# A change to a kernel

A Trainium2 kernel in raw Bass. Each change is traced through the code before it is run; then its result is given, and at the end why.

## The inputs

From the reference program:

~~~python
D_MODEL = 1024
BATCH = 1
SEQ = 1024
DEPTH = 1
CHUNK = 64
Q_BLOCK = 128
D_MIX = D_MODEL
SB_WIDTH = D_MIX // 2
SB_HEAD_DIM = 64
SB_HEADS = SB_WIDTH // SB_HEAD_DIM
GLA_WIDTH = D_MIX - SB_WIDTH
GLA_HEADS = 4
GLA_VAL_DIM = GLA_WIDTH // GLA_HEADS
GLA_KEY_DIM = GLA_VAL_DIM // 2
GLA_QK_WIDTH = GLA_HEADS * GLA_KEY_DIM
GLA_GATE_RANK = 16
GLA_GATE_TAU = 16.0
IN_SIZES = (SB_WIDTH, SB_WIDTH, SB_WIDTH, GLA_QK_WIDTH, GLA_QK_WIDTH, GLA_WIDTH, GLA_WIDTH, GLA_GATE_RANK)
IN_DIM = sum(IN_SIZES)
N_GROUPS = 4
EXPERTS_PER_GROUP = 8
N_EXPERTS = N_GROUPS * EXPERTS_PER_GROUP
TOP_K = 2
D_EXPERT = D_MODEL // 2
EXPERT_BLOCK = 128
EPS = 1e-6
kernel_name = 'hymba_sb_gla_hiermoe_block'
_drawn_inputs = setup_inputs
def setup_inputs(seed: int = 0) -> dict:
    key = jax.random.key(seed)
    ks = jax.random.split(key, 18)
    f = jnp.float32
    def nrm(k, shape, scale):
        return jax.random.normal(k, shape, f) * scale
    def gain(k, shape):
        return 1.0 + 0.02 * jax.random.normal(k, shape, f)
    L = DEPTH
    return {
        'x': jax.random.normal(ks[0], (BATCH, SEQ, D_MODEL), f),
        'attn_norm_g': gain(ks[1], (L, D_MODEL)),
        'w_in': nrm(ks[2], (L, D_MODEL, IN_DIM), D_MODEL ** -0.5),
        'sb_q_norm_g': gain(ks[3], (L, SB_HEAD_DIM)),
        'sb_k_norm_g': gain(ks[4], (L, SB_HEAD_DIM)),
        'sb_out_norm_g': gain(ks[5], (L, SB_HEADS, SB_HEAD_DIM)),
        'gla_gate_w2': nrm(ks[6], (L, GLA_GATE_RANK, GLA_QK_WIDTH), GLA_GATE_RANK ** -0.5),
        'gla_gate_b': nrm(ks[7], (L, GLA_QK_WIDTH), 0.1),
        'gla_out_norm_g': gain(ks[8], (L, GLA_VAL_DIM)),
        'w_out': nrm(ks[9], (L, D_MIX, D_MODEL), D_MIX ** -0.5),
        'ffn_norm_g': gain(ks[10], (L, D_MODEL)),
        'router_group_w': nrm(ks[11], (L, D_MODEL, N_GROUPS), D_MODEL ** -0.5),
        'router_group_b': nrm(ks[12], (L, N_GROUPS), 0.01),
        'router_expert_w': nrm(ks[13], (L, D_MODEL, N_EXPERTS), D_MODEL ** -0.5),
        'router_expert_b': nrm(ks[14], (L, N_EXPERTS), 0.01),
        'expert_w_gate': nrm(ks[15], (L, N_EXPERTS, D_MODEL, D_EXPERT), D_MODEL ** -0.5),
        'expert_w_up': nrm(ks[16], (L, N_EXPERTS, D_MODEL, D_EXPERT), D_MODEL ** -0.5),
        'expert_w_down': nrm(ks[17], (L, N_EXPERTS, D_EXPERT, D_MODEL), D_EXPERT ** -0.5),
    }
def setup_inputs(seed=0):
    import zlib
    import numpy as np
    out = dict(_drawn_inputs(seed))
    spreads = {}
    factors = {'sb_q_norm_g': 3.906,
     'sb_k_norm_g': 5.407,
     'gla_out_norm_g': 9.402,
     'router_group_b': 11.655,
     'router_expert_b': 16.17,
     'sb_out_norm_g': 4.951,
     'ffn_norm_g': 3.273}
    for name, (base, spread) in spreads.items():
        noise = np.random.default_rng([zlib.crc32(name.encode()), seed]).standard_normal(out[name].shape)
        drawn = base * np.exp(spread * noise) if base else spread * noise
        out[name] = __import__('jax').numpy.asarray(drawn.astype(out[name].dtype))
    for name, factor in factors.items():
        out[name] = (out[name] * factor).astype(out[name].dtype)
    return out
~~~

## The kernel

This version passes the check below. Parts that the changes do not touch are left out, as marked.

~~~python
import numpy as np
import concourse.bass as bass
from concourse import mybir
from contextlib import ExitStack
P = 128
D = 1024
T = 1024
TILES = T // P
KT = D // P
HALF = 512
SB_HEADS, SB_DIM = 8, 64
PAIRS = SB_HEADS // 2
GLA_HEADS, GLA_K, GLA_V = 4, 64, 128
# ... lines 14 to 18 left out
FF = 512
FT = FF // P
# ... lines 21 to 31 left out
SPLIT = 6
WIN_RAW, WIN_RING = 4, 6
# ... lines 34 to 39 left out
def hybrid_block_kernel(nc, x, attn_norm_g, w_in, sb_q_norm_g, sb_k_norm_g, sb_out_norm_g, gla_gate_w2,
# ... lines 41 to 45 left out
    ADD, SUB, MUL = ALU.add, ALU.subtract, ALU.mult
# ... lines 47 to 61 left out
    with ctx:
        def const(name, shape, dt=fp32):
            return ctx.enter_context(nc.sbuf_tensor(name, shape, dt))
        def sem(name):
            return ctx.enter_context(nc.semaphore(name))
        ident = const("ident", [P, P])
# ... lines 68 to 71 left out
        before = const("before", [P, P], bf16)
# ... lines 73 to 121 left out
        KB = 1024
# ... lines 123 to 125 left out
        def at(name, offset, shape, dt=fp32):
# ... lines 127 to 168 left out
        v_row = [at("v_row0", R3 + 8 * KB, [P, D]), at("v_row1", R1 + 96 * KB, [P, D])]
# ... lines 170 to 176 left out
        M = R1 + 96 * KB
        y_row = at("y_row", M, [P, D])
        xb = at("xb", M + 4 * KB, [P, D])
        xb_h = at("xb_h", M + 8 * KB, [P, KT, P], f32r)
        xb_l = at("xb_l", M + 12 * KB, [P, KT, P], f32r)
        silu = at("silu", M + 16 * KB, [P, FF])
        act_row = at("act_row", M + 18 * KB, [P, FF])
# ... lines 184 to 195 left out
        hot = [nxt(f"hot{i}", P) for i in range(2)]
# ... lines 197 to 201 left out
        banks = ctx.enter_context(nc.psum_tensor("banks", [P, 8, HALF], fp32))
        bank = [banks[:, i, :] for i in range(8)]
# ... lines 204 to 225 left out
        o_squared, o_mean, o_out, sb_rstd, sb_normed = (sem("o_squared"), sem("o_mean"), sem("o_out"), sem("sb_rstd"),
                                                        sem("sb_normed"))
        z_in = [sem(f"z_loaded{i}") for i in range(2)]
        z_h_ready, z_l_ready, fill_done = sem("z_h_ready"), sem("z_l_ready"), sem("fill_done")
# ... lines 230 to 235 stand in the diff
        g_turned, g_mixed, g_mixh, g_mixl = sem("g_turned"), sem("g_mixed"), sem("g_mixh"), sem("g_mixl")
        sb_turned, sb_mixh, sb_mixl = sem("sb_turned"), sem("sb_mixh"), sem("sb_mixl")
        raw_in = [sem(f"raw_loaded{i}") for i in range(RAW + 2)]
        hx = [sem(f"h_x_loaded{i}") for i in range(2)]
        gain2_in = sem("gain2_in")
        wo_done, h_ready, h_square, h_mean, h_rstd, v_ready = (sem("wo_done"), sem("h_ready"), sem("h_square"),
# ... lines 242 to 254 left out
        rows_in, idx_ready, x_turned, xh_ready, xl_ready = (sem("rows_in"), sem("idx_ready"), sem("x_turned"),
                                                            sem("xh_ready"), sem("xl_ready"))
        silu_done, act_done = sem("silu_done"), sem("act_done")
# ... lines 258 to 269 left out
        NZ = len(steps_z)
        ROW_END = {u["row"]: n for n, u in enumerate(steps_z) if u["last"]}
        TILE_END = {ROW_END[PAIRS * i + PAIRS - 1]: i for i in range(TILES)}
        FILL_UNITS = 12
# ... lines 274 to 276 left out
        for n in range(NZ):
# ... lines 278 to 284 left out
                filled = upto
        assert filled == FILL_STEPS
        FILL_LAST = fill_end[FILL_UNITS - 1]
# ... lines 288 to 294 stand in the diff
            return tile[:, 0:2 * n].rearrange("p (k n) -> p k n", n=n)
        def win_loads(m):
            return sum(2 if GROUPS[q // 4] == "gk" else 1 for q in range(m % WIN_RAW, m + 1, WIN_RAW))
        def win_splits(n):
            c, t = divmod(n, TILES)
            if c + 1 < len(GROUPS):
                return {2: [4 * c + 4], 4: [4 * c + 5], 6: [4 * c + 6, 4 * c + 7]}.get(t, [])
            return []
        def kq_index(n):
            return {"k": n, "q": n - UNITS + 2 * TILES}.get(GROUPS[n // TILES])
        def raw_slot(m):
            if m in (12, 13):
                return RAW + m - 12
            return (m + 4) % RAW if m < 12 else (m + 2) % RAW
        def raw_count(m):
            return sum(raw_slot(k) == raw_slot(m) for k in range(m + 1))
        block = ctx.enter_context(nc.Block())
        @block.sync
        def _(sp_e):
# ... lines 314 to 328 left out
            for r in range(2):
                half = slice(SB_DIM * r, SB_DIM * (r + 1))
                sp_e.dma_start(q_gain[half, :], sb_q_norm_g.rearrange("a d -> d a"),
                               allow_slow_non_contiguous=True).then_inc(kq_gain_in, 16)
                sp_e.dma_start(k_gain[half, :], sb_k_norm_g.rearrange("a d -> d a"),
# ... lines 334 to 382 left out
            sp_e.wait_ge(a_done, NZ)
# ... lines 384 to 392 left out
            sp_e.wait_ge(pv_done, NZ)
            sp_e.wait_ge(gate_stored, 16 * 2 * GLA_HEADS)
            sp_e.wait_ge(wo_l_ready, 4)
            for t in range(TILES):
                sp_e.wait_ge(v_ready, t + 1)
                sp_e.dma_start(out_t[t], h_row[t % 2][:, :]).then_inc(h_stored[t % 2], 16)
                sp_e.dma_start(v_dram[P * t:P * (t + 1), :], v_row[t % 2][:, :]).then_inc(v_stored[t % 2], 16)
# ... lines 400 to 409 left out
            for m in range(10, 22):
                i, j = (m + 2) // 6, (m + 2) % 6
                if m == 12:
                    sp_e.wait_ge(x_turned, 1)
# ... lines 414 to 449 left out
        def _(pool):
# ... lines 451 to 486 left out
            for t in range(1, TILES):
                pool.wait_ge(square_done, t + 1)
                nc.gpsimd.tensor_tensor(x_in[t][:, :], x_in[t][:, :], gain1[:, :], MUL).then_inc(x_gained, 1)
# ... lines 490 to 498 left out
            nc.gpsimd.tensor_tensor(router_w[:, :, :], router_w[:, :, :], router_gain[:, :].rearrange("p (k a) -> p k a", a=1).broadcast_to(
                [P, KT, LOGITS]), MUL).then_inc(prepared, 1)
# ... lines 501 to 504 left out
            def load_gv(t):
                if t >= 2:
                    pool.wait_ge(g_kv, 2 * t - 2)
# ... lines 508 to 513 left out
            def norm_sb(t):
                pool.wait_ge(sb_rstd, 1 if t < TILES - 1 else 2)
                rows = o_sb[:, t, :].rearrange("p (h n) -> p h n", n=SB_DIM)
                nc.gpsimd.tensor_tensor(rows, rows, o_rs[:, t, :].rearrange("p (h a) -> p h a", a=1).broadcast_to(
                    [P, SB_HEADS, SB_DIM]), MUL).then_inc(sb_normed, 1)
# ... lines 519 to 526 left out
            pool.wait_ge(qk_done, NZ)
# ... lines 528 to 562 left out
            nc.gpsimd.dma_start(xb[:, :], own_dram[0:P, :]).then_inc(rows_in, 16)
# ... lines 564 to 571 left out
            pool.wait_ge(x_turned, 1)
            nc.gpsimd.dma_start(xb[:, :], own_dram[P:2 * P, :]).then_inc(rows_in, 16)
# ... lines 574 to 600 left out
            def rows(i):
                nc.gpsimd.tensor_copy(scatter_row[:, :], table[:, bass.ds(i, 1), :].rearrange("p a c -> p (a c)")).then_inc(row_ready, 1)
            def scatter(i):
                def move(n):
                    pool.indirect_dma_start(out=out_rows, out_offset=bass.IndirectOffsetOnAxis(ap=scatter_row[0:n, 0:1], axis=0),
                                            in_=y_row[0:n, :], in_offset=None, bounds_check=T - 1, oob_is_err=False,
                                            compute_op=ADD).then_inc(y_added, 16)
                by_size(i, move)
            pool.wait_ge(control_ready, 1)
            pool.wait_ge(x_turned, 2)
# ... lines 611 to 616 left out
            pool.wait_ge(x_turned, 3)
# ... lines 618 to 646 left out
        def _(pe):
            mm = nc.tensor.matmul
            def three(ps, lh, ll, rh, rl, start, stop):
                mm(ps, lh, rh, start=start, stop=False)
                mm(ps, lh, rl, start=False, stop=False)
                return mm(ps, ll, rh, start=False, stop=stop)
            def turn_u(t):
# ... lines 654 to 657 left out
                rows = u_row[t % 2][:, :].rearrange("p (d k) -> p k d", k=KT)
# ... lines 659 to 662 left out
            def unit(n):
# ... lines 664 to 673 left out
                for k in range(KT):
# ... lines 675 to 677 left out
                    wh, wl = win_view(win_h[m % WIN_RING], m), win_view(win_l[m % WIN_RING], m)
# ... lines 679 to 691 left out
            def after_unit(n):
# ... lines 693 to 695 left out
                if 0 <= t < TILES:
# ... lines 697 to 699 left out
                    nc.tensor.transpose(bank[7][0:RANK, HALF - P:HALF], glr_s[:, t % 2, :], ident[:, :]).then_inc(glr_turned, 1)
                t, r = divmod(n - 2 * TILES, 2)
                if 0 <= t < TILES and r == 0:
# ... lines 703 to 707 left out
                    mm(bank[7][:, 0:256], glr_t[:, P * t:P * t + P], gate_w2[:, :], start=True, stop=True).then_inc(g_logit, 1)
# ... lines 709 to 724 left out
            def fill(n, pos):
                for s in fill_plan.get((n, pos), ()):
# ... lines 727 to 736 left out
                    last = three(bank[7], z_h[b % 2][:, k, :], z_l[b % 2][:, k, :], u_h[:, k, tok], u_l[:, k, tok],
# ... lines 738 to 740 left out
            def scores(n):
# ... lines 742 to 746 left out
                for h in range(2):
                    row = slice(64 * h, 64 * h + 64)
                    last = mm(z[h], q_t[row, u["i"], u["pair"], :], k_t[row, u["pair"], u["lo"]:u["lo"] + u["w"]],
                              start=True, stop=True)
                if u["top"]:
                    for h in range(2):
                        last = mm(z[h][:, u["w"] - P:u["w"]], ident_b[:, :], causal_neg[:, :], start=False, stop=True,
                                  skip_group_check=True)
                last.then_inc(qk_done, 1)
            def turn_a(n):
# ... lines 757 to 762 left out
                for h in range(2):
                    for j in range(u["w"] // P):
                        last = nc.tensor.transpose(bank[4 + h][:, P * j:P * j + P], beta[n % 3][:, h, P * j:P * j + P],
                                                   ident[:, :])
                last.then_inc(a_turned_sb, 1)
            def values(n):
# ... lines 769 to 772 left out
                if first:
                    if u["i"] == TILES - 1:
                        pe.wait_ge(gate_ready, 2 * GLA_HEADS)
                    elif u["i"]:
# ... lines 777 to 779 left out
                for h in range(2):
                    hd = 2 * u["pair"] + h
                    for j in range(u["w"] // P):
                        last = mm(o_bank[:, SB_DIM * hd:SB_DIM * (hd + 1)], prob[n % 2][:, h, P * j:P * j + P],
                                  v_s[:, u["lo"] // P + j, SB_DIM * hd:SB_DIM * (hd + 1)], start=first and h == 0 and j == 0,
                                  stop=True, skip_group_check=True)
# ... lines 786 to 804 stand in the diff
            def read_state(t, c):
                n = 2 * t + c
                pe.wait_ge(g_state, n + 1)
# ... lines 808 to 811 left out
                for p in range(2):
                    last = mm(bank[6][64 * c:64 * c + 64, 256 * p:256 * p + 256],
                              gq_t[:, p, CHUNK * n:CHUNK * n + CHUNK], state[n % 3][:, p, :], start=True, stop=True)
                last.then_inc(g_o, 1)
# ... lines 816 to 822 stand in the diff
                    scores(n)
                if n == 1:
                    turn_kq(UNITS - 1)
                fill(n, 0)
                if 2 <= n < NZ + 2:
# ... lines 828 to 831 left out
                if n in GLA_EARLY:
                    GLA_EARLY[n]()
            def turn_gla(t):
# ... lines 835 to 839 left out
                for h in range(GLA_HEADS):
                    last = nc.tensor.transpose(bank[5][:, P * h:P * h + P], go_n[:, P * h:P * h + P], ident[:, :])
                last.then_inc(g_turned, 1)
            def turn_sb(t):
# ... lines 844 to 848 left out
                for p in range(PAIRS):
                    last = nc.tensor.transpose(bank[4][:, P * p:P * p + P], o_sb[:, t, P * p:P * p + P], ident[:, :])
                last.then_inc(sb_turned, 1)
            def turn_h(t):
                pe.wait_ge(h_ready, t + 1)
# ... lines 854 to 857 left out
                rows = h_row[t % 2][:, :].rearrange("p (d k) -> p k d", k=KT)
                for k in range(KT):
                    last = nc.tensor.transpose(bank[4 + k // 4][:, P * (k % 4):P * (k % 4 + 1)], rows[:, k, :],
                                               ident[:, :])
                last.then_inc(v_turned, 1)
            def route(t):
# ... lines 864 to 866 left out
                for k in range(KT):
                    last = mm(bank[5][:, 0:LOGITS], v_t[:, k, :], router_w[:, k, :], start=k == 0, stop=k == KT - 1)
                last.then_inc(logit_done, 1)
            def rank_tile(t):
# ... lines 871 to 874 left out
                for b in range(t + 1):
                    last = mm(bank[7][:, 256:256 + EXPERTS], (before if b == t else ones_b)[:, :], chosen_any[:, b, :],
                              start=b == 0, stop=b == t)
                last.then_inc(ranked, 1)
            def count():
                pe.wait_ge(dest_ready, 2 * TILES)
                for b in range(TILES):
                    last = mm(bank[7][:, 0:EXPERTS], ones_b[:, :], chosen_any[:, b, :], start=b == 0, stop=b == TILES - 1)
# ... lines 883 to 885 left out
            keys_values(1, 0)
            for t in range(TILES):
                pe.wait_ge(sb_mixl, t + 1)
                if t >= 2:
                    pe.wait_ge(h_ready, t - 1)
                for k in range(KT):
# ... lines 892 to 895 left out
                    for half in range(2):
                        col = slice(HALF * half, HALF * half + HALF)
                        last = three(bank[2 * (t % 2) + half], mix_h[t % 2][:, k, :], mix_l[t % 2][:, k, :],
# ... lines 899 to 903 left out
                    if t == 0 and k == 1:
                        keys_values(1, 1)
                    if k == (0 if t else 2) and t + 1 < TILES:
                        read_states(t + 1)
                    if k == 1 and t >= 1:
                        turn_h(t - 1)
                    if k == (2 if t else 3) and t + 2 < TILES:
                        keys_values(t + 2, 0)
# ... lines 912 to 915 left out
                    if k == 4 and t + 2 < TILES:
                        keys_values(t + 2, 1)
                    if k == 5 and t + 1 < TILES:
                        turn_gla(t + 1)
                    if k == 6 and t == TILES - 1:
# ... lines 921 to 962 stand in the diff
                pe.wait_ge(act_done, i + 1)
                rows = act_row[:, :].rearrange("p (f k) -> p k f", k=FT)
                for k in range(FT):
                    last = nc.tensor.transpose(bank[4][:, P * k:P * k + P], rows[:, k, :], ident[:, :])
                last.then_inc(a_turned, 1)
            def down(i, m0, first=False):
# ... lines 969 to 973 left out
                for j in range(2):
                    pe.wait_ge(ew_l_ready, count + j + 1)
                    wh = ew_h[(slot0 + j) % SPLIT][:, :].rearrange("p (k n) -> p k n", n=D)
                    wl = ew_l[(slot0 + j) % SPLIT][:, :].rearrange("p (k n) -> p k n", n=D)
                    for kk in range(2):
                        k = 2 * j + kk
                        for half in range(2):
                            col = slice(HALF * half, HALF * half + HALF)
                            last = three(bank[5 + half][:, :], a_h[:, k, :], a_l[:, k, :], wh[:, kk, col], wl[:, kk, col],
# ... lines 983 to 1003 left out
        def _(act):
# ... lines 1005 to 1014 left out
            def split_win(m):
# ... lines 1016 to 1023 left out
                A(win_h[m % WIN_RING][:, 0:n], win_raw[m % WIN_RAW][:, 0:n], ACT.Copy).then_inc(win_h_ready, 1)
# ... lines 1025 to 1044 left out
            def kq_evict(n):
# ... lines 1046 to 1050 left out
                if q < TILES:
                    A(k_t[:, :, P * t:P * t + P], src, ACT.Copy, scale=kq_gain[:, :]).then_inc(kq_out, 1)
                else:
                    A(q_t[:, t, :, :], src, ACT.Copy).then_inc(kq_out, 1)
# ... lines 1055 to 1060 left out
            def drain(n):
# ... lines 1062 to 1066 left out
                elif GROUPS[c] == "gk":
# ... lines 1068 to 1070 left out
                    A(glr_s[:, t % 2, :], src[:, 256:256 + RANK], ACT.Copy).then_inc(unit_out, 1)
                elif GROUPS[c] == "v":
                    A(v_s[:, t, :], src, ACT.Copy).then_inc(unit_out, 1)
                else:
                    if t >= 2:
                        act.wait_ge(gv_stored[t % 2], 16 * (t // 2))
                    A(gv_out[t % 2][:, :], src, ACT.Copy).then_inc(unit_out, 1)
# ... lines 1078 to 1094 left out
                if 0 <= t < TILES:
# ... lines 1096 to 1098 left out
                    A(glr_t[0:RANK, P * t:P * t + P], bank[7][0:RANK, HALF - P:HALF], ACT.Copy).then_inc(glr_out, 1)
# ... lines 1100 to 1110 left out
            def split_z(b):
# ... lines 1112 to 1114 left out
                A(z_h[b % 2][:, :, :], z_raw[b % 2][:, :, :], ACT.Copy).then_inc(z_h_ready, 1)
# ... lines 1116 to 1138 left out
            def fill_out(f):
                act.wait_ge(fill_done, f + 1)
                if f < 4:
                    if f == 0:
                        act.wait_ge(g_kdec, TILES)
                    A(gq_t[:, f // 2, HALF * (f % 2):HALF * (f % 2 + 1)], bank[7], ACT.Copy, scale=GLA_K ** -0.5).then_inc(gq_out, 1)
# ... lines 1145 to 1148 left out
            def wo_high(n):
# ... lines 1150 to 1152 left out
                for kk in range(2):
                    k = 2 * n + kk
                    last = A(wo_h[:, k, :], src[:, kk, :], ACT.Copy, scale=mix_gain[:, k:k + 1])
                last.then_inc(wo_h_ready, 1)
            def evict_o(i, m):
# ... lines 1158 to 1162 left out
                A(o_sb[:, i, :], o_bank, ACT.Copy).then_inc(o_out, 1)
            def go_square(t):
# ... lines 1165 to 1167 left out
                A(go_sq[:, :], bank[6], ACT.Square, scale=GLA_V ** -0.5).then_inc(g_sq, 1)
# ... lines 1169 to 1174 left out
            for n in range(NZ + 4):
                if n - 4 in TILE_END and n - 4 < NZ - 1:
                    evict_o(TILE_END[n - 4], n - 4)
                if n < NZ:
# ... lines 1179 to 1189 left out
                if 2 <= n < NZ + 2:
# ... lines 1191 to 1194 left out
                    A(prob[m % 2][:, :, 0:w], pair_view(4, w), ACT.Copy).then_inc(prob_ready, 1)
# ... lines 1196 to 1201 left out
                if n in WO_SPLIT:
                    wo_high(WO_SPLIT[n])
                if n == NZ:
                    nc.scalar.preload_act_table_set("natural_log_exp_and_others")
# ... lines 1206 to 1213 stand in the diff
                if guard:
                    act.wait_ge(ew_used, count - SPLIT + 1)
                A(ew_h[slot % SPLIT][:, :], raw[raw_slot][:, :], ACT.Copy).then_inc(ew_h_ready, 1)
            def sb_high(t):
# ... lines 1218 to 1220 left out
                A(mix_h[t % 2][:, 0:4, :], bank[4].rearrange("p (k n) -> p k n", n=P), ACT.Copy).then_inc(sb_mixh, 1)
            def go_high(t):
                act.wait_ge(g_mixed, t + 1)
                A(mix_h[t % 2][:, 4:8, :], go_mix[t % 2][:, :, :], ACT.Copy).then_inc(g_mixh, 1)
            def square_h(t):
                act.wait_ge(h_ready, t + 1)
# ... lines 1227 to 1231 left out
                A(v_row[t % 2][:, :], h_row[t % 2][:, :], ACT.Square, accum_out=stat[:, 3:4]).then_inc(h_square, 1)
# ... lines 1233 to 1235 left out
            def evict_h(t):
# ... lines 1237 to 1239 left out
                for b in range(2):
                    last = A(v_t[:, 4 * b:4 * b + 4, :], bank[4 + b].rearrange("p (k n) -> p k n", n=P), ACT.Copy)
# ... lines 1242 to 1249 left out
            evict_o(TILES - 1, NZ - 1)
# ... lines 1251 to 1253 left out
            for w in range(TILES):
# ... lines 1255 to 1262 left out
                if w == TILES - 1:
                    act.wait_ge(g_mixed, TILES)
                    high(0, 0, raw_slot(0), raw_count(0), guard=False)
                if t < TILES:
                    go_rstd(t)
                    sb_high(t)
                    go_high(t)
# ... lines 1270 to 1282 stand in the diff
                return 0 if isinstance(i, int) and i == 0 else (4 if isinstance(i, int) and i == 1 else 6 * i - 2)
            def back(i):
                act.wait_ge(down_count, down_value(i))
                act.wait_ge(row_ready, i + 1)
                for b in range(2):
                    last = A(y_row[:, HALF * b:HALF * b + HALF], bank[5 + b][:, :], ACT.Copy,
# ... lines 1289 to 1293 left out
            def a_high(i):
                act.wait_ge(a_turned, i + 1)
                A(a_h[:, :, :], bank[4][:, :].rearrange("p (k n) -> p k n", n=P), ACT.Copy).then_inc(ah_ready, 1)
            act.wait_ge(wo_done, TILES - 1)
            high(1, 1, raw_slot(1), raw_count(1), guard=False)
            square_h(TILES - 1)
            rstd_h(TILES - 1)
            evict_h(TILES - 1)
            act.wait_ge(wo_done, TILES)
# ... lines 1303 to 1311 stand in the diff
                high(4 + j, 4 + j, raw_slot(4 + j), raw_count(4 + j))
                if j == 2:
                    silu_of(0)
            x_high(1)
            for j in range(4, 6):
                high(4 + j, 4 + j, raw_slot(4 + j), raw_count(4 + j))
            a_high(0)
            def step(i, last=False):
                def piece(j):
                    if isinstance(i, int):
                        high(6 * i + 4 + j, 4 + j, raw_slot(6 * i + 4 + j), raw_count(6 * i + 4 + j))
                    else:
                        high(6 * i + 4 + j, 4 + j, j, i - 2 + raw_count(16 + j))
# ... lines 1325 to 1327 left out
                if last:
                    high(6 * i + 4, 4, 0, i - 2 + raw_count(16))
# ... lines 1330 to 1334 left out
                if last:
                    high(6 * i + 5, 5, 1, i - 2 + raw_count(17))
# ... lines 1337 to 1347 left out
            for b in range(2):
                last = A(y_row[:, HALF * b:HALF * b + HALF], bank[5 + b][:, :], ACT.Copy,
# ... lines 1350 to 1352 left out
        def _(dve):
# ... lines 1354 to 1359 left out
            def low(dst, src, high):
                return V.tensor_tensor(dst, src, high.bitcast(fp32), SUB)
            dve.wait_ge(fixed, 1)
            V.tensor_copy(ident_b[:, :], ident[:, :]).then_inc(fixed, 1)
# ... lines 1364 to 1369 left out
            def win_low(m):
                dve.wait_ge(win_h_ready, m + 1)
                n = 2 * WIDTH[GROUPS[m // 4]]
                low(win_l[m % WIN_RING][:, 0:n], win_raw[m % WIN_RAW][:, 0:n], win_h[m % WIN_RING][:, 0:n]).then_inc(win_l_ready, 1)
            def mean_of(t):
                dve.wait_ge(square_done, t + 1)
                V.tensor_scalar(row_mean[:, t:t + 1], row_sum[:, t:t + 1], 1.0 / D, EPS, MUL, ADD).then_inc(mean_done, 1)
# ... lines 1377 to 1380 left out
            def drain(n):
                q = kq_index(n)
                if q is not None:
# ... lines 1384 to 1388 left out
                    V.tensor_tensor(heads(kn[:, :]), heads(bank[4 + n % 2]), per_head(kq_rs[:, q % 2, :], SB_DIM),
                                    MUL).then_inc(kn_ready, 1)
# ... lines 1391 to 1393 left out
                if 0 <= t < TILES and r == 0:
# ... lines 1395 to 1399 left out
                    V.scalar_tensor_tensor(out=log_g[:, :], in0=log_g[:, :], scalar=-1.0, in1=bank[7][:, 0:256],
                                           op0=MUL, op1=ALU.min).then_inc(g_log, 1)
                if 0 <= t < TILES and r == 1:
                    dve.wait_ge(g_exp, t + 1)
                    V.tensor_tensor(k_dec[:, t, :], k_dec[:, t, :], decay[:, :], MUL).then_inc(g_kdec, 1)
            mean_of(0)
            dve.wait_ge(gain_in, 16)
            for t in range(TILES):
# ... lines 1408 to 1412 left out
                if t == 0:
                    V.scalar_tensor_tensor(out=u_row[0][:, :], in0=x_in[0][:, :], scalar=row_rstd[:, 0:1], in1=gain1[:, :],
                                           op0=MUL, op1=MUL).then_inc(u_ready, 1)
                    win_low(0)
                    win_low(1)
                else:
                    dve.wait_ge(x_gained, t)
                    V.tensor_scalar(u_row[t % 2][:, :], x_in[t][:, :], row_rstd[:, t:t + 1], None, MUL).then_inc(u_ready, 1)
                    u_low(t - 1)
                if t == 1:
# ... lines 1423 to 1425 left out
                    link(V.tensor_scalar(q_gain[:, :], q_gain[:, :], SB_DIM ** -0.5, None, MUL))
                    V.tensor_tensor(kq_gain[:, :], q_gain[:, :], k_gain[:, :], MUL).then_inc(kq_gain_ready, 1)
# ... lines 1428 to 1432 left out
            def wo_low(n):
                dve.wait_ge(wo_h_ready, n + 1)
                src = raw[WO_SLOT[n]][:, :].rearrange("p (k n) -> p k n", n=D)
                for kk in range(2):
                    k = 2 * n + kk
                    last = V.scalar_tensor_tensor(out=wo_l[:, k, :], in0=src[:, kk, :], scalar=mix_gain[:, k:k + 1],
                                                  in1=wo_h[:, k, :].bitcast(fp32), op0=MUL, op1=SUB)
# ... lines 1440 to 1446 stand in the diff
                else:
                    dve.wait_ge(g_state, n)
                if n >= 3:
                    dve.wait_ge(g_o, n - 2)
                for p in range(2):
                    for h in range(2):
# ... lines 1453 to 1459 stand in the diff
                last = V.memset(tails[i][:, :, T:T + 1], 1.0)
            link(last)
            for n in range(NZ + 4):
                if n - 4 in TILE_END and n - 4 < NZ - 1:
# ... lines 1464 to 1466 left out
                if n < NZ:
# ... lines 1468 to 1470 left out
                    for h in range(2):
                        part = row[:, h, c0:c1][:, ::-1]
                        last = V.tensor_tensor_scan(out=part, data0=part, data1=part,
                                                    initial=1.0 if u["top"] else row[:, h, c1:c1 + 1], op0=MUL, op1=ALU.min)
# ... lines 1475 to 1477 left out
                    V.tensor_tensor(beta[n % 3][:, :, 0:u["w"]], beta[n % 3][:, :, 0:u["w"]], row[:, :, c0 + 1:c1 + 1],
                                    MUL).then_inc(a_done, 1)
                for g in range(2 * GLA_HEADS):
                    if fill_end[4 + g] == n:
                        dve.wait_ge(sig_done, g + 1)
# ... lines 1483 to 1492 stand in the diff
                    dve.wait_ge(g_rs, t)
                V.reduce_sum(go_ms[:, :], go_sq[:, :].rearrange("p (h n) -> p h n", n=GLA_V), axis=AX.X).then_inc(g_ms, 1)
            def go_norm(t):
# ... lines 1496 to 1498 left out
                V.tensor_tensor(go_n[:, :].rearrange("p (h n) -> p h n", n=GLA_V), bank[6].rearrange("p (h n) -> p h n", n=GLA_V),
                                per_head(go_rs[:, :], GLA_V), MUL).then_inc(g_normed, 1)
            def sb_low(t):
                dve.wait_ge(sb_mixh, t + 1)
                low(mix_l[t % 2][:, 0:4, :], bank[4].rearrange("p (k n) -> p k n", n=P), mix_h[t % 2][:, 0:4, :]).then_inc(sb_mixl, 1)
            def go_gate(t):
# ... lines 1505 to 1508 left out
                V.tensor_tensor(go_mix[t % 2][:, :, :], bank[5].rearrange("p (k n) -> p k n", n=P), gate_in[:, :, :],
                                MUL).then_inc(g_mixed, 1)
            def go_low(t):
                dve.wait_ge(g_mixh, t + 1)
                low(mix_l[t % 2][:, 4:8, :], go_mix[t % 2][:, :, :], mix_h[t % 2][:, 4:8, :]).then_inc(g_mixl, 1)
            def add_h(t):
                dve.wait_ge(wo_done, t + 1)
                dve.wait_ge(hx[t % 2], 16 * (t // 2 + 1))
                for b in range(2):
                    c = slice(HALF * b, HALF * b + HALF)
                    last = V.tensor_tensor(h_row[t % 2][:, c], h_row[t % 2][:, c], bank[2 * (t % 2) + b], ADD)
                last.then_inc(h_ready, 1)
            def mean_h(t):
                dve.wait_ge(h_square, t + 1)
                V.tensor_scalar(stat[:, 4:5], stat[:, 3:4], 1.0 / D, EPS, MUL, ADD).then_inc(h_mean, 1)
            def norm_h(t):
# ... lines 1525 to 1527 left out
                V.scalar_tensor_tensor(out=v_row[t % 2][:, :], in0=h_row[t % 2][:, :], scalar=stat[:, 5:6], in1=gain2[:, :],
                                       op0=MUL, op1=MUL).then_inc(v_ready, 1)
            def take_logits(t):
                dve.wait_ge(logit_done, t + 1)
                dve.wait_ge(h_rstd, t + 1)
                V.scalar_tensor_tensor(out=grp_logits[:, 0:N_GROUPS], in0=bank[5][:, 0:N_GROUPS], scalar=stat[:, 5:6],
                                       in1=router_bias[:, 0:N_GROUPS], op0=MUL, op1=ADD)
                V.scalar_tensor_tensor(out=exp_logits[:, :], in0=bank[5][:, N_GROUPS:LOGITS], scalar=stat[:, 5:6],
                                       in1=router_bias[:, N_GROUPS:LOGITS], op0=MUL, op1=ADD).then_inc(logit_out, 1)
            def choose(t):
# ... lines 1538 to 1540 left out
                V.tensor_scalar(stat[:, 6:7], top_val[:, 0, 0:1], -1.0, None, MUL).then_inc(r_max, 1)
                link(V.tensor_copy(r_small[:, 8:9], top_idx[:, 0, 0:1]))
                link(V.tensor_scalar(r_small[:, 12:16], iota[:, 0:N_GROUPS], r_small[:, 8:9], None, ALU.is_equal))
                link(V.tensor_tensor(masked[:, :].rearrange("p (e g) -> p e g", g=N_GROUPS),
                                     exp_logits[:, :].rearrange("p (g e) -> p e g", g=N_GROUPS),
                                     r_small[:, 12:16].rearrange("p (a g) -> p a g", a=1).broadcast_to(
                                         [P, PER_GROUP, N_GROUPS]), MUL))
# ... lines 1548 to 1552 left out
                link(V.scalar_tensor_tensor(out=expert_of[:, t, :], in0=r_small[:, 8:9].broadcast_to([P, 2]),
                                            scalar=float(PER_GROUP), in1=r_small[:, 16:18], op0=MUL, op1=ADD))
# ... lines 1555 to 1557 left out
                V.tensor_tensor(chosen_any[:, t, :], chosen[:, t, 0, :], chosen[:, t, 1, :], ADD).then_inc(chosen_ready, 1)
            def weigh(t):
                dve.wait_ge(r_exp, t + 1)
                dve.wait_ge(r_ratio, t + 1)
                link(V.scalar_tensor_tensor(out=stat[:, 10:11], in0=stat[:, 9:10], scalar=1.0, in1=stat[:, 7:8],
                                            op0=ADD, op1=MUL))
# ... lines 1564 to 1566 left out
                V.tensor_tensor(gates[:, 1:2], stat[:, 11:12], stat[:, 9:10], MUL).then_inc(routed, 1)
                dve.wait_ge(routed, t + 1)
            def place_tile(t):
                mine = rank[:, 2 * t:2 * t + 2]
                dve.wait_ge(ranked, t + 1)
                if t >= TILES - 2:
                    key = hot_key[:, t % 2:t % 2 + 1]
                    link(V.scalar_tensor_tensor(out=key, in0=chosen_any[:, t, 0:1], scalar=FAR, in1=bank[7][:, 256:257],
                                                op0=MUL, op1=ADD))
                    V.tensor_scalar(hot[t % 2][:, :], iota[:, :], FAR, key, ADD, ALU.is_equal).then_inc(hot_ready, 1)
                link(V.tensor_tensor(own_rank[:, :, :], bank[7][:, 256:256 + EXPERTS].rearrange("p (a e) -> p a e", a=1).broadcast_to(
                    [P, 2, EXPERTS]), chosen[:, t, :, :], MUL))
                link(V.reduce_sum(mine, own_rank[:, :, :], axis=AX.X))
                V.tensor_scalar(dest_f[:, 0:2], mine, float(P), FAR, ALU.is_ge, MUL)
                link(V.scalar_tensor_tensor(out=dest_f[:, 2:4], in0=expert_of[:, t, :], scalar=float(P), in1=mine,
                                            op0=MUL, op1=ADD))
                V.tensor_tensor(dest[:, t, 0:2].bitcast(i32), dest_f[:, 0:2], dest_f[:, 2:4], ADD).then_inc(dest_ready, 1)
                V.scalar_tensor_tensor(out=dest[:, t, 2:4].bitcast(i32), in0=mine, scalar=float(EXPERTS), in1=expert_of[:, t, :],
                                       op0=MUL, op1=ADD).then_inc(dest_ready, 1)
                dve.wait_ge(dest_ready, 2 * (t + 1))
            def low_piece(count, slot, raw_slot):
                dve.wait_ge(ew_h_ready, count + 1)
                low(ew_l[slot % SPLIT][:, :], raw[raw_slot][:, :], ew_h[slot % SPLIT][:, :]).then_inc(ew_l_ready, 1)
# ... lines 1590 to 1597 stand in the diff
            next_state(3)
            for w in range(TILES):
                t, r = w + 1, w - 1
                if r >= 0:
# ... lines 1602 to 1610 left out
                if t + 1 < TILES:
                    next_state(2 * t + 2)
                if r >= 0:
                    norm_h(r)
                if w == TILES - 1:
                    low_piece(0, 0, raw_slot(0))
# ... lines 1617 to 1620 left out
                if t + 1 < TILES:
                    next_state(2 * t + 3)
# ... lines 1623 to 1632 left out
            mean_h(TILES - 1)
            norm_h(TILES - 1)
            low_piece(1, 1, raw_slot(1))
            take_logits(TILES - 1)
# ... lines 1637 to 1643 stand in the diff
            before_v = before_it[:, :].rearrange("p (n e) -> p n e", e=EXPERTS)
            over_v = over[:, :].rearrange("p (e m) -> p e m", m=STEPS)
            def count_blocks():
                dve.wait_ge(counted, 1)
# ... lines 1648 to 1654 left out
                link(V.tensor_tensor_scan(out=end_extra[:, :], data0=zeros[:, :], data1=n_extra[:, :], initial=0.0, op0=ADD, op1=ADD))
                V.scalar_tensor_tensor(out=ctl_f[:, 18:18 + EXPERTS], in0=counts, scalar=float(MOVED[1]),
                                       in1=ctl_f[:, 18:18 + EXPERTS], op0=ALU.is_gt, op1=ADD)
# ... lines 1658 to 1662 left out
                V.tensor_scalar(empty[:, :], counts, slot[:, 0:1], FAR, ALU.is_le, MUL)
                link(V.tensor_copy(control[:, :], ctl_f[:, :]))
                V.tensor_tensor(source[:, 0:EXPERTS].bitcast(i32), source[:, 0:EXPERTS].bitcast(i32), empty[:, :], ADD).then_inc(
                    control_ready, 1)
            def find_extra():
                link(V.tensor_tensor(before_v, product, per_row(n_extra[:, :], EXPERTS, EXTRA), MUL))
                link(V.reduce_sum(start_at[:, :], before_v, axis=AX.X))
                link(V.scalar_tensor_tensor(out=level[:, :], in0=start_at[:, :], scalar=-float(P * EXPERTS), in1=level_base[:, :],
# ... lines 1671 to 1690 stand in the diff
            dve.wait_ge(control_ready, 1)
            blocks = dve.value_load(control[0:1, 0:1], min_val=0, max_val=MAX_BLOCKS - 1 - EXPERTS) + EXPERTS
            for j in range(2, 4):
                low_piece(4 + j, 4 + j, raw_slot(4 + j))
# ... lines 1695 to 1698 left out
            for j in range(4, 6):
                low_piece(4 + j, 4 + j, raw_slot(4 + j))
            a_low(0)
            def step(i, last=False):
                def slot(j):
                    return raw_slot(6 * i + 4 + j) if isinstance(i, int) else j
                if not last:
                    for j in range(3):
                        low_piece(6 * i + 4 + j, 4 + j, slot(j))
                if last:
                    low_piece(6 * i + 4, 4, 0)
                activate(i, 6 * i + 2)
                if not last:
                    low_piece(6 * i + 7, 7, slot(3))
                    x_low(i + 1)
                if last:
                    low_piece(6 * i + 5, 5, 1)
                else:
                    for j in range(4, 6):
                        low_piece(6 * i + 4 + j, 4 + j, slot(j))
# ... lines 1719 to 1741 left out
~~~

## The check

Each version is built for the chip and then run in the instruction-level simulator with its race detector on. The run must end, and the outputs must be finite and agree with the reference within bounds. A version can fail by a data race, a semaphore race, a deadlock, NaN or inf, wrong values, a read of memory that it has not written, or a refusal by the build. The simulator fills memory that was never written with NaN and refuses most reads of bytes that still belong to an earlier tile.

## Change 1, to the kernel above

~~~diff
--- before.py
+++ after.py
@@ -230,6 +230,7 @@
         gq_out, sig_done, gate_ready, gate_stored = sem("gq_out"), sem("sig_done"), sem("gate_ready"), sem("gate_stored")
         wo_in = [sem(f"wo_loaded{i}") for i in range(2)]
         wo_h_ready, wo_l_ready = sem("wo_h_ready"), sem("wo_l_ready")
+        first_half = sem("first_half")
         gv_loaded, gate_loaded = [sem(f"gv_loaded{i}") for i in range(2)], sem("gate_loaded")
         g_kv, g_state, g_o, g_sq, g_ms, g_rs, g_normed = (sem("g_kv"), sem("g_state"), sem("g_o"), sem("g_sq"), sem("g_ms"),
                                                          sem("g_rs"), sem("g_normed"))
@@ -288,7 +289,7 @@
         Z_SPLIT = {1: 1}
         for b in range(2, FILL_UNITS // 2):
             Z_SPLIT[b] = fill_end[2 * b - 3]
-        WO_SPLIT = {FILL_LAST + d: n for n, d in enumerate((2, 3, 5, 6))}
+        WO_SPLIT = {FILL_LAST + d: n for n, d in enumerate((2, 3, 5, 7))}
         WO_SLOT = (1, 2, 1, 2)
         def win_view(tile, m):
             n = WIDTH[GROUPS[m // 4]]
@@ -786,19 +787,19 @@
                 last.then_inc(pv_done, 1)
             def keys_values(t, c):
                 n = 2 * t + c
-                kv_bank = bank[7 if t else 6]
+                kv_bank, col0 = (bank[7], 0) if t else (bank[6], 256 * c)
                 if c == 0:
                     pe.wait_ge(gv_loaded[t % 2], 16 * (t // 2 + 1))
                     if t <= 1:
                         pe.wait_ge(o_out, TILES - 1 + t)
-                if n:
+                if t:
                     pe.wait_ge(g_state, n)
                 if c == 0 and t >= 4:
                     pe.wait_ge(dest_ready, 2 * (t - 3))
                 tok = slice(CHUNK * c, CHUNK * c + CHUNK)
                 for p in range(2):
                     for h in range(2):
-                        last = mm(kv_bank[64 * h:64 * h + 64, GLA_V * p:GLA_V * (p + 1)],
+                        last = mm(kv_bank[64 * h:64 * h + 64, col0 + GLA_V * p:col0 + GLA_V * (p + 1)],
                                   k_dec[tok, t, P * p + 64 * h:P * p + 64 * h + 64],
                                   gv_in[t % 2][tok, GLA_V * (2 * p + h):GLA_V * (2 * p + h + 1)], start=True, stop=True)
                 last.then_inc(g_kv, 1)
@@ -816,7 +817,10 @@
             def read_states(t):
                 for c in range(2):
                     read_state(t, c)
-            GLA_EARLY = {NZ - 4: lambda: keys_values(0, 0), NZ - 3: lambda: keys_values(0, 1), NZ - 1: lambda: read_states(0)}
+            def first_keys_values():
+                keys_values(0, 0)
+                keys_values(0, 1)
+            GLA_EARLY = {NZ - 4: first_keys_values, NZ + 1: lambda: read_states(0)}
             pe.wait_ge(fixed, 2)
             for n in range(NZ + 3):
                 if n < NZ:
@@ -921,42 +925,53 @@
                         rank_tile(TILES - 2)
             def d_slices(rows):
                 return rows[:, :].rearrange("p (d k) -> p k d", k=KT)
-            def first_rows():
+            def first_rows(half, start):
                 pe.wait_ge(rows_in, 16)
-                for k in range(KT):
-                    mm(bank[2 + k // 4][:, P * (k % 4):P * (k % 4 + 1)], d_slices(xb)[:, k, :], ident[:, :],
-                       start=k % 4 == 0, stop=True, skip_group_check=True)
-            def add_rows(t):
+                for k in range(4 * half, 4 * half + 4):
+                    mm(bank[half][:, P * (k % 4):P * (k % 4 + 1)], d_slices(xb)[:, k, :], ident[:, :],
+                       start=start and k % 4 == 0, stop=True, skip_group_check=True)
+            def add_rows(t, half, start=False):
                 pe.wait_ge(hot_ready, t - (TILES - 2) + 1)
                 pe.wait_ge(v_ready, t + 1)
-                for k in range(KT):
-                    last = mm(bank[2 + k // 4][:, P * (k % 4):P * (k % 4 + 1)], d_slices(v_row[t % 2])[:, k, :], hot[t % 2][:, :],
-                              start=False, stop=True, skip_group_check=True)
+                for k in range(4 * half, 4 * half + 4):
+                    last = mm(bank[half][:, P * (k % 4):P * (k % 4 + 1)], d_slices(v_row[t % 2])[:, k, :], hot[t % 2][:, :],
+                              start=start and k % 4 == 0, stop=True, skip_group_check=True)
                 return last
+            pe.wait_ge(h_ready, TILES - 1)
+            add_rows(TILES - 2, 0, start=True)
             turn_h(TILES - 1)
+            first_rows(1, True)
             route(TILES - 1)
-            first_rows()
-            add_rows(TILES - 2)
+            first_rows(0, False)
+            add_rows(TILES - 2, 1)
             rank_tile(TILES - 1)
-            add_rows(TILES - 1).then_inc(x_turned, 1)
+            add_rows(TILES - 1, 0).then_inc(first_half, 1)
             count()
+            add_rows(TILES - 1, 1).then_inc(x_turned, 1)
             def turn_rows(i):
                 pe.wait_ge(rows_in, 16 * (i + 1))
                 rows = xb[:, :].rearrange("p (d k) -> p k d", k=KT)
                 for k in range(KT):
-                    last = nc.tensor.transpose(bank[2 + k // 4][:, P * (k % 4):P * (k % 4 + 1)], rows[:, k, :], ident[:, :])
+                    last = nc.tensor.transpose(bank[k // 4][:, P * (k % 4):P * (k % 4 + 1)], rows[:, k, :], ident[:, :])
                 last.then_inc(x_turned, 1)
             def gate_up(i, m0):
                 count, slot0 = m0
-                pe.wait_ge(xh_ready, i + 1)
-                pe.wait_ge(xl_ready, i + 1)
+                whole = not (isinstance(i, int) and i == 0)
+                if whole:
+                    pe.wait_ge(xh_ready, i + 1)
+                    pe.wait_ge(xl_ready, i + 1)
+                else:
+                    pe.wait_ge(first_half, 3)
                 for j in range(4):
+                    if j == 1 and not whole:
+                        pe.wait_ge(xh_ready, 1)
+                        pe.wait_ge(xl_ready, 1)
                     pe.wait_ge(ew_l_ready, count + j + 1)
                     wh = ew_h[(slot0 + j) % SPLIT][:, :].rearrange("p (k n) -> p k n", n=FF)
                     wl = ew_l[(slot0 + j) % SPLIT][:, :].rearrange("p (k n) -> p k n", n=FF)
                     for kk in range(4):
                         k = 4 * (j % 2) + kk
-                        last = three(bank[j // 2][:, :], xb_h[:, k, :], xb_l[:, k, :], wh[:, kk, :], wl[:, kk, :],
+                        last = three(bank[2 + j // 2][:, :], xb_h[:, k, :], xb_l[:, k, :], wh[:, kk, :], wl[:, kk, :],
                                      start=k == 0, stop=k == KT - 1)
                     last.then_inc(ew_used, 1)
             def turn_act(i):
@@ -1206,8 +1221,8 @@
                     act.wait_ge(o_mean, TILES - 1)
                     link(A(o_rs[:, 0:TILES - 1, :], o_ms[:, 0:TILES - 1, :], ACT.Ln, bias=eps_col[:, :]))
                     A(o_rs[:, 0:TILES - 1, :], o_rs[:, 0:TILES - 1, :], ACT.Exp, scale=-0.5).then_inc(sb_rstd, 1)
+                if n == NZ + 1:
                     go_square(0)
-                if n == NZ + 1:
                     go_rstd(0)
             def high(count, slot, raw_slot, uses, guard=True):
                 act.wait_ge(raw_in[raw_slot], 16 * uses)
@@ -1270,13 +1285,16 @@
                 if w:
                     route_exp(w - 1)
             def x_high(i):
+                if isinstance(i, int) and i == 0:
+                    act.wait_ge(first_half, 1)
+                    A(xb_h[:, 0:4, :], bank[0][:, :].rearrange("p (k n) -> p k n", n=P), ACT.Copy).then_inc(first_half, 1)
                 act.wait_ge(x_turned, i + 1)
-                for b in range(2):
-                    last = A(xb_h[:, 4 * b:4 * b + 4, :], bank[2 + b][:, :].rearrange("p (k n) -> p k n", n=P), ACT.Copy)
+                for b in range(1 if isinstance(i, int) and i == 0 else 0, 2):
+                    last = A(xb_h[:, 4 * b:4 * b + 4, :], bank[b][:, :].rearrange("p (k n) -> p k n", n=P), ACT.Copy)
                 last.then_inc(xh_ready, 1)
             def silu_of(i):
                 act.wait_ge(gate_or_up(i, 2)[0], gate_or_up(i, 2)[1])
-                A(silu[:, :], bank[0][:, :], ACT.Silu).then_inc(silu_done, 1)
+                A(silu[:, :], bank[2][:, :], ACT.Silu).then_inc(silu_done, 1)
             def gate_or_up(i, j):
                 return ew_used, used_before(i) + j
             def used_before(i):
@@ -1303,9 +1321,9 @@
             for m in (2, 3):
                 high(m, m, raw_slot(m), raw_count(m), guard=False)
             route_exp(TILES - 1)
-            for j in range(2):
-                high(4 + j, 4 + j, raw_slot(4 + j), raw_count(4 + j), guard=False)
+            high(4, 4, raw_slot(4), raw_count(4), guard=False)
             x_high(0)
+            high(5, 5, raw_slot(5), raw_count(5), guard=False)
             act.wait_ge(control_ready, 1)
             blocks = act.value_load(control[0:1, 0:1], min_val=0, max_val=MAX_BLOCKS - 1 - EXPERTS) + EXPERTS
             for j in range(2, 4):
@@ -1440,7 +1458,7 @@
                 last.then_inc(wo_l_ready, 1)
             def next_state(n):
                 t, c = divmod(n, 2)
-                kv_bank = bank[7 if t else 6]
+                kv_bank, col0 = (bank[7], 0) if t else (bank[6], 256 * c)
                 dve.wait_ge(g_kv, n + 1)
                 if n == 0:
                     dve.wait_ge(prepared, STATES)
@@ -1453,7 +1471,7 @@
                         r, col = slice(64 * h, 64 * h + 64), slice(GLA_V * h, GLA_V * (h + 1))
                         last = V.scalar_tensor_tensor(out=state[n % 3][r, p, col], in0=state[(n - 1) % 3][r, p, col],
                                                       scalar=gstat[r, t, 2 * p + c:2 * p + c + 1],
-                                                      in1=kv_bank[r, GLA_V * p:GLA_V * (p + 1)], op0=MUL, op1=ADD)
+                                                      in1=kv_bank[r, col0 + GLA_V * p:col0 + GLA_V * (p + 1)], op0=MUL, op1=ADD)
                 last.then_inc(g_state, 1)
             dve.wait_ge(unit_done, UNITS)
             for i in range(2):
@@ -1483,10 +1501,11 @@
                         if g:
                             dve.wait_ge(gate_stored, 16 * g)
                         V.tensor_tensor(gate_out[:, :], bank[7], gate_sig[:, :], MUL).then_inc(gate_ready, 1)
-                if n in WO_SPLIT:
+                if WO_SPLIT.get(n, 2) < 2:
                     wo_low(WO_SPLIT[n])
-                if NZ - 3 <= n < NZ - 1:
-                    next_state(n - (NZ - 3))
+                if n == NZ - 1:
+                    next_state(0)
+                    next_state(1)
             def go_mean(t):
                 dve.wait_ge(g_sq, t + 1)
                 if t:
@@ -1590,8 +1609,10 @@
             go_mean(0)
             go_norm(0)
             sb_low(0)
+            wo_low(2)
             go_gate(0)
             go_low(0)
+            wo_low(3)
             next_state(2)
             dve.wait_ge(o_squared, TILES)
             V.reduce_sum(o_ms[:, TILES - 1, :], heads(o_sq[:, :]), axis=AX.X).then_inc(o_mean, 1)
@@ -1637,7 +1658,6 @@
             choose(TILES - 1)
             place_tile(TILES - 1)
             weigh(TILES - 1)
-            low_piece(2, 2, raw_slot(2))
             def per_row(ap, width, n):
                 return ap.rearrange("p (a e) -> p a e", a=1).broadcast_to([P, n, width])
             product = by_expert[:, :].rearrange("p (n e) -> p n e", e=EXPERTS)
@@ -1671,20 +1691,24 @@
                                             op0=MUL, op1=ADD))
                 V.tensor_tensor(extra_at[:, :].bitcast(i32), ctl_f[:, 2:18], level[:, :], ADD).then_inc(extra_found, 1)
             def x_low(i):
+                if isinstance(i, int) and i == 0:
+                    dve.wait_ge(first_half, 2)
+                    low(xb_l[:, 0:4, :], bank[0][:, :].rearrange("p (k n) -> p k n", n=P), xb_h[:, 0:4, :]).then_inc(first_half, 1)
                 dve.wait_ge(xh_ready, i + 1)
-                for b in range(2):
-                    last = low(xb_l[:, 4 * b:4 * b + 4, :], bank[2 + b][:, :].rearrange("p (k n) -> p k n", n=P),
+                for b in range(1 if isinstance(i, int) and i == 0 else 0, 2):
+                    last = low(xb_l[:, 4 * b:4 * b + 4, :], bank[b][:, :].rearrange("p (k n) -> p k n", n=P),
                                xb_h[:, 4 * b:4 * b + 4, :])
                 last.then_inc(xl_ready, 1)
             def activate(i, used):
                 dve.wait_ge(silu_done, i + 1)
                 dve.wait_ge(ew_used, used)
-                V.tensor_tensor(act_row[:, :], silu[:, :], bank[1][:, :], MUL).then_inc(act_done, 1)
+                V.tensor_tensor(act_row[:, :], silu[:, :], bank[3][:, :], MUL).then_inc(act_done, 1)
             def a_low(i):
                 dve.wait_ge(ah_ready, i + 1)
                 low(a_l[:, :, :], bank[4][:, :].rearrange("p (k n) -> p k n", n=P), a_h[:, :, :]).then_inc(al_ready, 1)
             x_low(0)
-            low_piece(3, 3, raw_slot(3))
+            for j in (2, 3):
+                low_piece(j, j, raw_slot(j))
             count_blocks()
             for j in range(2):
                 low_piece(4 + j, 4 + j, raw_slot(4 + j))
~~~

### Trace

1. Hunks in order.
 - A new semaphore `first_half` is added.
 - The last `WO_SPLIT` offset goes from 6 to 7.
 - `keys_values` for t = 0 uses bank 6 at column 256*c, and its `g_state` wait now applies only when t is nonzero.
 - `GLA_EARLY` issues both first keys_values at NZ-4 and moves read_states(0) to NZ+1.
 - The row turn is split into halves. It moves to banks 0/1, and gate/up moves to banks 2/3. gate_up(0) waits on `first_half`.
 - ACT: go_square(0) moves to NZ+1. x_high, silu and the order of high(4)/high(5) change.
 - DVE: next_state columns change, next_state(0) and (1) both run at NZ-1, and wo_low(2)/(3) move after sb_low(0). low_piece(2) moves, and x_low and activate use the new banks.

2. First keys and values. For c = 0 the four matmuls write bank 6 columns 0..255, for c = 1 columns 256..511. Each has `start=True`, and the second call clears bits over the whole bank. The Trainium skill's PSUM page says only bits are cleared, never data. Nothing accumulates here, so columns 0..255 keep their values. `next_state` uses the same `col0`, so n = 0 reads 0..255 and n = 1 reads 256..511.

3. Does next_state(0) read bank 6 while keys_values(0, 1) still writes it? Its own wait on PE is only `dve.wait_ge(g_kv, 1)`, and a same-bank access counts as a collision whatever the columns. The call now sits at DVE iteration NZ-1, after that iteration's scan over `row` and its `a_done` increment. That scan consumes values made from scores(NZ-1), whose `qk_done` PE raises three iterations after the pair at NZ-4. PE matmuls complete in program order, so both pairs have completed before then. The consuming waits of ACT and DVE are left out, but the data dependence requires them. Ordered.

4. Does read_states(0) overwrite bank 6 under next_state(1)? The printed wait is `pe.wait_ge(g_state, n + 1)`, which is 1 for c = 0. Lines 808 to 811 are left out. In the old version read_states(0) at PE NZ-1 had the same exposure: next_state(1) ran at DVE NZ-2, after that iteration's `a_done`, and nothing printed at PE NZ-1 waits for it before read_state(0, 0) writes. The bank and reader are the same as before, so the change makes no new exposure. The printed lines show no full closing wait; it must lie in the omitted lines.

5. Early GLA chain, looked at for a cycle. PE at NZ-4 waits `o_out` 7. DVE at NZ-1 does states 0 and 1 with `g_kv` 2 already reached. PE at NZ+1 reads states after turning unit NZ-1, which needs `a_done` NZ, incremented before next_state. ACT at NZ+1 copies prob for unit NZ-1, then runs go_square(0) and go_rstd(0). The latter needs go_mean(0), which DVE reaches after its loop. PE's values(NZ-1) needs that prob copy, which precedes go_square. No cycle.

6. w_out split. wo_high still runs inside ACT's loop to NZ+3. Units number 4*(4*1+4*2) = 48 if a unit spans up to 512 keys, and the first values of tile 7 wait for `gate_ready` 8, so the fill must end near unit 43 at the latest. FILL_LAST+7 is then at most about 50, within 51. wo_low(0) and (1) stay in DVE's loop; (2) and (3) come after sb_low(0), keeping increment order 1, 2, 3, 4.
 SP waits `wo_l_ready` 4 before its output loop, and DVE needs nothing from that loop before wo_low(3).

7. Does PE read wo_l k = 4..7 before it is written? Previously sb_mixl itself followed all wo_low in DVE order; now it does not, and wo_low(3) even follows go_low(0). A `wo_l_ready` wait in the output loop would lie in lines 892 to 895, which are left out. No printed line shows its absence. `wo_l_ready` is stepped once per two k slices, the form such a wait needs. This stays a residual risk.

8. Row halves, bits. PE order is add_rows(6, 0, start), turn_h(7), first_rows(1, True), route, first_rows(0, False), add_rows(6, 1), rank_tile(7), add_rows(7, 0), count, add_rows(7, 1).
 Bank 0: k = 0 starts and clears bits; k = 1..3 find clear bits and overwrite; the xb pass and tile 7 then add. Bank 1: k = 4 starts, and 5..7 overwrite; tiles 6 and 7 then add. Each half has exactly one start and three contributions.

9. Are banks 0/1 free then? Tile 6 used 2*(6%2)+b = 0 and 1; `add_h(6)` raises `h_ready` to 7, and `pe.wait_ge(h_ready, TILES - 1)` waits 7. Tile 7 used banks 2/3; turn_h(7) waits `h_ready` 8 before gate_up starts on them. v_row[0] has no writer after tile 6.

10. Could the earlier hot_ready wait deadlock? add_rows(6, 0) waits `hot_ready` 1 and `v_ready` 7. place_tile(6) must stand before printed line 1633, since lines 1633 on are printed through weigh(7). Its rank_tile(6) is issued at k = 6 of tile 7. None of this needs turn_h(7). first_rows(1) now precedes route(7); rows_in could already not depend on rank_tile(7), and the pool waits between are left out.

11. `first_half` by value. PE raises 1 after add_rows(7, 0). ACT waits 1, writes xb_h 0..3 and raises 2. DVE waits 2, writes xb_l 0..3 and raises 3. PE waits 3. Each increment follows the previous wait, so no other increment can meet a wait. gate_up j = 0 reads k = 0..3 only; j = 1 reads k = 4..7 after `xh_ready` 1 and `xl_ready` 1.

12. Does the tail circle? `count` waits dest_ready 16 from place_tile(7), which needs rank_tile(7), issued earlier. ACT's x_high(0) then needs x_turned 1, while DVE does place_tile, weigh, x_low. weigh needs route_exp(7), which precedes high(4). low_piece(2)/(3) need `ew_h_ready` 3 and 4, both before x_high. high(5) comes before ACT's control wait, and count_blocks needs only lows 2 and 3 ahead of it. Counts stay in order.

13. Later blocks. turn_rows(1) writes banks 0/1 that x_low(0) read; PE waited `xl_ready` 1 in gate_up(0). silu reads bank 2 and activate bank 3, matching `bank[2 + j // 2]`, under the same waits. SP's `x_turned` 1 and pool's xb reload still follow the last read of xb and v_row, as x_turned now comes with add_rows(7, 1). ACT reading bank 0 while PE writes bank 1 is separate banks.

14. Weighing. No printed line gives a certain fault. The riskiest new access is next_state(0) reading bank 6 beside keys_values(0, 1); the move to `if n == NZ - 1` closes it through the scores chain. The moved wo_low(2)/(3) and the unseen guard of read_state(0, 0) would, if unguarded, show as a data race or a refused read. A pass is forecast.

Verdict before the run: it passes the check (chance of passing: 80 in 100).

### Result

The version failed with a data race.

~~~text
PsumBankConflict: PSUM bank conflict (core 0): PE WRITE(banks) and the earlier PE WRITE(banks) both use PSUM bank 6, partitions 0-31, and nothing orders them: the earlier instruction is PE instruction #2059 and engine PE is only synchronized with PE instructions through #2028. PSUM collision: two Tensor Engine matmuls from different row tiles (stationary operands at SBUF partitions 0 and 64, tiling mode 64x64) write the same PSUM bank quadrant (partitions 0-63 and 0-63) without ordering. The PE array runs different row tiles of one tiling mode concurrently; on trn2 this is NRT error 1004 (PSUM_COLLISION) at 4 or more fp32 columns per matmul and silently wrong sums at 1-2 columns.
Prior Instruction I-4614 :  PE Matmult out=[dt.float32@banks_set+3200:[[4096, 64], [1, 128]]] in=[dt.float32@gv_in0_110_set+256:[[512, 64], [1, 128]], dt.float32@k_dec_54_set+128:[[2048, 64], [1, 64]]] start_tensor_calc=True stop_tensor_calc=True tile_size=(64, 64) tile_position=(0, 0) 
Current Instruction I-4616 :  PE Matmult out=[dt.float32@banks_set+3328:[[4096, 64], [1, 128]]] in=[dt.float32@gv_in0_110_set+32768:[[512, 64], [1, 128]], dt.float32@k_dec_54_set+131072:[[2048, 64], [1, 64]]] start_tensor_calc=True stop_tensor_calc=True tile_size=(64, 64) tile_position=(64, 0) 
~~~

## Trying a fix

The message names two TensorE writes to bank 6, partitions 0-63. I-4614 starts at 3200 = 6*512 + 128: `keys_values(0, 0)`, p = 1, h = 0, row tile 0. I-4616 starts at 3328 = 6*512 + 256: `keys_values(0, 1)`, p = 0, h = 0, row tile 64. The earlier write is PE #2059, while PE is synchronized only through #2028. `first_keys_values` issues the calls back to back, and changing `if n:` to `if t:` removed the `g_state` 1 wait between them. Disjoint columns still share a bank, and queue order does not order row tiles. The second call must wait for the first's matmuls. Their last one raises `g_kv`, so `g_kv` 1 suffices; restoring `g_state` 1 would deadlock, since `next_state(0)` now follows later PE work. Later tiles keep their `g_state` wait.

~~~diff
--- before.py
+++ after.py
@@ -795,4 +795,6 @@
                 if t:
                     pe.wait_ge(g_state, n)
+                elif c:
+                    pe.wait_ge(g_kv, n)
                 if c == 0 and t >= 4:
                     pe.wait_ge(dest_ready, 2 * (t - 3))
~~~

For t = 0, c = 1, n is 1, and the first call's last matmul has already been issued when PE waits, so no cycle arises. The second `g_kv` increment follows that wait, which keeps `next_state(0)`'s count safe. Both column ranges and the early pairing remain. Remaining risk is what the first fault hid: the left-out guards of `wo_l` for the delayed `wo_low` calls and of `read_state`. A pass is more likely than not. Chance of passing: 81 in 100.

The patched version passed the check.

The pass confirms that the wait on `g_kv` orders the two row tiles; the patched version was not run on a chip. It cures the fault with one PE wait. The early pair, the column split and the later `read_states(0)` remain. The forecast's left-out guards for `wo_l` and `read_state` stay unseen, though the run raised no fault there. The run points to no other printed place that needs mending.

## Why change 1 failed

The deciding rule is on the Trainium skill's PSUM page: different row tiles must not write one bank × quadrant at once, and software has to keep them apart. Before the change, `if n:` made chunk 1 wait for `next_state(0)`, which had waited for chunk 0's `g_kv`. A chip would be harmed: the page gives error 1004 from 4 fp32 columns, and these matmuls write 128.

The trace in hindsight. Step 2 went wrong. It asked only about cleared bits: "Nothing accumulates here, so columns 0..255 keep their values." It never asked whether two TensorE writes to bank 6 may overlap. Step 3 then used "PE matmuls complete in program order" only for PE against DVE, and treated "a same-bank access counts as a collision" as a matter between engines. Completion in order does not stop two row tiles from running together.

Step 14 was therefore false in "No printed line gives a certain fault", and the access it called riskiest was DVE's read, not the second PE write. Two printed lines showed the fault: `tok = slice(CHUNK * c, CHUNK * c + CHUNK)` gives the chunks different row tiles, and `if n:` becoming `if t:` drops the wait.

Step 4 closed partly by likeness to the old version, which passed; that is evidence, not proof.

To carry over. When a change drops a wait between two matmul groups that share a PSUM bank, or makes two groups share one, compare the start partitions of their stationary operands: different row tiles of one tiling mode that write the same quadrant need a completion wait or an explicit drain between them even on disjoint columns, because program order on TensorE does not separate them.
